# A change to a kernel

A Trainium2 kernel in raw Bass. Each change is traced through the code before it is run; then its result is given, and at the end why.

## The inputs

From the reference program:

~~~python
D_MODEL = 1024
BATCH = 1
SEQ = 512
DEPTH = 2
HEAD_DIM = 64
N_HEADS = D_MODEL // HEAD_DIM
BRANCH_WIDTH = N_HEADS * HEAD_DIM
N_MIXERS = 2
DILATED_PAIRS = ((128, 1), (512, 4), (2048, 16))
N_DIL_GROUPS = len(DILATED_PAIRS)
T5_BUCKETS = 32
T5_MAX_DISTANCE = 1024
GRID_W = 64
NA_ROWS = 8
NA_COLS = 16
NA_COL_BLOCK = 16
NA_SLAB = NA_COL_BLOCK + NA_COLS
RMS_EPS = 1e-6
NEG_INF = -1e30
N_A_LAYERS = (DEPTH + N_MIXERS - 1) // N_MIXERS
N_B_LAYERS = DEPTH // N_MIXERS
A_IN_COLS = N_DIL_GROUPS * 3 * BRANCH_WIDTH + BRANCH_WIDTH
B_IN_COLS = 4 * BRANCH_WIDTH
DEPTH_2 = 1
RWKV_HEADS = 8
RWKV_HEAD_DIM = 64
RWKV_WIDTH = RWKV_HEADS * RWKV_HEAD_DIM
DECAY_LORA = 64
ICLR_LORA = 64
GN_EPS = 64e-5
ATT_HEADS = 8
ATT_HEAD_DIM = 64
ATT_WIDTH = ATT_HEADS * ATT_HEAD_DIM
KV_LATENT = 128
IDX_HEADS = 8
IDX_HEAD_DIM = 64
TOPK_MAX = 256
Q_BLOCK = 128
NUM_BUCKETS = 32
MAX_DISTANCE = 128
NORM_EPS = 1e-6
N_SHIFT = 3 * RWKV_WIDTH + DECAY_LORA + ICLR_LORA
def setup_inputs(seed=0):
    out = dict(first_inputs(seed))
    for name, value in second_inputs(seed + 1).items():
        if name != "x":
            out[name + "_2"] = value
    return out
def setup_inputs(seed=0):
    import zlib
    import numpy as np
    out = dict(_drawn_inputs(seed))
    spreads = {}
    factors = {'norm_gain': 8.0,
     'a_q_gain': 8.0,
     'a_k_gain': 8.0,
     't5_bias': 8.0,
     'b_q_gain': 8.0,
     'b_k_gain': 8.0,
     'b_rpb': 7.016,
     'ada_b_2': 5.012,
     'norm_g_2': 4.584,
     'w2_2': 7.31,
     'a0_2': 2.811,
     'k_k_2': 49.984,
     'k_a_2': 4.95,
     'lnx_g_2': 64.0,
     'lnx_b_2': 200.0,
     'kv_norm_g_2': 24.944,
     'w_uk_2': 3.067,
     'rel_bias_2': 42.914,
     'w0_2': 3.783}
    for name, (base, spread) in spreads.items():
        noise = np.random.default_rng([zlib.crc32(name.encode()), seed]).standard_normal(out[name].shape)
        drawn = base * np.exp(spread * noise) if base else spread * noise
        out[name] = __import__('jax').numpy.asarray(drawn.astype(out[name].dtype))
    for name, factor in factors.items():
        out[name] = (out[name] * factor).astype(out[name].dtype)
    return out
~~~

## The kernel

This version passes the check below. Parts that the changes do not touch are left out, as marked.

~~~python
from contextlib import ExitStack
import numpy as np
import concourse.bass as bass
from concourse import mybir
F32 = mybir.dt.float32
F32R = mybir.dt.float32r
ALU = mybir.AluOpType
ACT = mybir.ActivationFunctionType
P = 128
SEQ = 512
D = 1024
KT = D // P
# ... lines 13 to 15 left out
EPS = 1e-6
MODS = 3 * KT
ADA_SLOTS = 3
# ... lines 19 to 25 stand in the diff
T5_BUCKETS = 32
REL = 256
A_ROWS = 9
# ... lines 29 to 36 left out
LINE = 16
# ... lines 38 to 40 left out
def shape_constants():
# ... lines 42 to 44 left out
    parts["ones"] = np.ones((P, P))
# ... lines 46 to 111 left out
    T.held = []
# ... lines 113 to 115 left out
def stage_in(nc, T, I, next_src):
    with ExitStack() as ctx:
        sb = lambda n, s: ctx.enter_context(nc.sbuf_tensor(n, s, F32))
        sem = lambda n: T.sem(n)
        ps_t = ctx.enter_context(nc.psum_tensor("si_turn", [P, 4, 512], F32))
        ps_rows = ctx.enter_context(nc.psum_tensor("si_rows", [P, 2, 512], F32))
        ps_ss = ctx.enter_context(nc.psum_tensor("si_ss", [P, 512], F32))
# ... lines 123 to 132 left out
        s_sq, s_ss, s_ln, s_eps = sem("si_sq"), sem("si_ss"), sem("si_ln"), sem("si_eps")
        sq = sb("si_sq_x", [P, KT, SEQ])
# ... lines 135 to 138 left out
        s_wh, s_wl = sem("si_w_high"), sem("si_w_low")
# ... lines 140 to 144 left out
        with nc.Block() as block:
# ... lines 146 to 182 left out
            def _(pe):
# ... lines 184 to 192 left out
                def sum_squares(j):
                    pe.wait_ge(s_add, j + 1)
                    mm = nc.tensor.matmul(ps_ss[:, :], T.ones, sq[:, 2 * j, :], start=(j == 0), stop=(j == 3))
                    if j == 3:
                        mm.then_inc(s_ss, 1)
# ... lines 198 to 215 left out
            def _(act):
# ... lines 217 to 223 left out
                def split_high(j):
                    act.wait_ge(s_w[j], 16)
                    nc.scalar.activation(T.wh[:, j, :, :], raw[:, j, :, :], ACT.Copy).then_inc(s_wh, 1)
                for k in range(KT):
                    act.wait_ge(s_kept, k + 1)
                    nc.scalar.activation(sq[:, k, :], T.X0[:, k, :], ACT.Square).then_inc(s_sq, 1)
                nc.scalar.activation(T.pair_ones_r, T.pair_ones, ACT.Copy)
                act.wait_ge(s_rowmm, 1)
                nc.scalar.activation(rows[:, 0, :], ps_rows[:, 0, :], ACT.Copy).then_inc(s_rows, 1)
                split_high(0)
                act.wait_ge(s_rowmm, 2)
                for g, w in ((0, 256), (1, 512), (2, C_REL - 512)):
                    at = slice(32 * g, 32 * g + 32)
                    nc.scalar.activation(rows[at, 1, 0:w], ps_rows[at, 1, 0:w], ACT.Copy).then_inc(s_rows, 1)
# ... lines 238 to 240 left out
                nc.scalar.activation(T.rn[:, :], ps_ss[:, :], ACT.Ln, scale=1.0 / D, bias=T.eps[:, 0:1]).then_inc(s_ln, 1)
                act.wait_ge(s_ln, 1)
                nc.scalar.activation(T.rn[:, :], T.rn[:, :], ACT.Exp, scale=-0.5).then_inc(s_ln, 1)
                act.wait_ge(s_ng, 48)
            @block.vector
            def _(dve):
                nc.vector.memset(T.eps[:, 0:1], EPS).then_inc(s_eps, 1)
                for k in range(KT):
                    dve.wait_ge(s_turn, k + 1)
                    nc.vector.tensor_copy(T.X0[:, k, :], ps_t[:, k % 4, :]).then_inc(s_kept, 1)
                    if k % 2:
                        dve.wait_ge(s_sq, k + 1)
                        nc.vector.tensor_tensor(sq[:, k - 1, :], sq[:, k - 1, :], sq[:, k, :], ALU.add).then_inc(s_add, 1)
def add_square(nc, dve, T, sq, squared, added, k):
# ... lines 255 to 257 left out
    nc.vector.tensor_tensor(T.rn[:, :], T.rn[:, :], sq[:, k % 2, :], ALU.add).then_inc(added, 1)
def split_product(nc, out, lh, ll, rh, rl, first, last):
    nc.tensor.matmul(out, lh, rl, start=first, stop=False)
    nc.tensor.matmul(out, ll, rh, start=False, stop=False)
    return nc.tensor.matmul(out, lh, rh, start=False, stop=last)
# ... lines 263 to 277 stand in the diff
    GATE = NQK
    UNITS = NQK + 1 + (2 if L.turn_v else 4)
    NR = NQK + (2 if L.turn_v else 1)
# ... lines 281 to 285 left out
    STEPS = PAIRS * ROWS
# ... lines 287 to 290 left out
    X, Y, HH, HL = L.x, L.y, T.HH, T.HL
    N_RING = NR * PAIRS + KT
    order = [("ring", n) for n in range(PRE, RING)]
    feed = {}
    for p in range(PAIRS):
        for u in range(UNITS):
            now = []
            if u < NR and NR * p + u + RING < N_RING:
                now.append(("ring", NR * p + u + RING))
            if u in L.v_after:
                now.append(("v", p, L.v_after.index(u)))
# ... lines 302 to 309 left out
    T.slot0 = (slot0 + N_RING) % RING
    def wait_split(eng, b):
        if b in place:
            eng.wait_ge(s_wl, place[b] + 1)
    def wait_slot_free(eng, b):
        if b[0] == "v":
            if b[1]:
                eng.wait_ge(s_proj, UNITS * b[1])
        elif b[0] == "next":
            eng.wait_ge(s_op, KT - RING + b[1] + 1)
        elif b[1] >= RING:
            p, u = divmod(b[1] - RING, NR)
            if p < PAIRS:
                eng.wait_ge(s_proj, UNITS * p + u + 1)
            else:
                eng.wait_ge(s_op, b[1] - RING - NR * PAIRS + 1)
    def slot_of(b):
        if b[0] == "v":
            return RING + b[2]
        return (slot0 + b[1] + (N_RING if b[0] == "next" else 0)) % RING
    def high(i):
        return wh[:, i] if i < RING else wvh[:, i - RING]
    def low(i):
# ... lines 333 to 344 left out
    with ExitStack() as ctx:
        sb = lambda n, s: ctx.enter_context(nc.sbuf_tensor(f"{name}_{n}", s, F32))
        pb = lambda n, s: ctx.enter_context(nc.psum_tensor(f"{name}_{n}", s, F32))
        rb = lambda n, s: ctx.enter_context(nc.sbuf_tensor(f"{name}_{n}", s, F32R))
        sem = lambda n: T.sem(f"{name}_{n}")
        raw = sb("w_raw", [P, RAW, KT, P])
        wh, wl = T.wh, T.wl
# ... lines 352 to 356 left out
        sq = sb("sq", [P, 2, SEQ])
        sqh, sql = rb("sq_high", [P, SEQ]), rb("sq_low", [P, SEQ])
        gtmp = sq[:, 0, :]
        rn = sb("rn", [P, SEQ])
        bias = sb("bias", [P, BH, L.bias_cols])
# ... lines 362 to 364 left out
        gains = sb("gains", [P, NQK])
        ngain = T.norm_gain[:, L.index, :]
# ... lines 367 to 371 left out
        if L.masked:
# ... lines 373 to 381 left out
            ps_mod = pb("mod", [P, 512])
            s_cin, s_ce, s_c, s_mod = sem("c_in"), sem("c_exp"), sem("c_step"), sem("mod")
            s_ada = [sem(f"ada{i}") for i in range(ADA_SLOTS)]
        ps_proj = pb("proj", [P, 2, 512])
# ... lines 386 to 391 stand in the diff
        s_hh, s_yh = sem("h_high"), sem("y_high")
        s_yl = sem("y_low")
# ... lines 394 to 400 stand in the diff
        s_sqh, s_sql = sem("sq_high"), sem("sq_low")
        s_ge, s_gs = sem("gate_exp"), sem("gate_step")
# ... lines 403 to 409 left out
        in_slot = [[u for u in range(UNITS) if L.at[u] == s] for s in range(SLOTS)]
        block = ctx.enter_context(nc.Block())
        @block.sync
        def _(sp):
# ... lines 414 to 426 left out
            for n in range(RAW, len(order)):
                sp.wait_ge(s_wl, n - RAW + 1)
                load(n)
        @block.tensor
        def _(pe):
            def sum_squares(p, u):
                n = NQK * p + u
                pe.wait_ge(s_sql, n + 1)
                if n:
                    pe.wait_ge(s_ln, n)
                nc.tensor.matmul(ps_ss[:, :], T.pair_ones_r, sql[:, :], start=True, stop=False)
# ... lines 438 to 457 stand in the diff
                        mm = nc.tensor.transpose(out[:, c * P:(c + 1) * P], vfm[:, c * P:(c + 1) * P], T.ident)
                else:
                    c = u - GATE - 1
                    if c == 0:
                        pe.wait_ge(s_wl, place["v", p, G - 1] + 1)
                    cs = slice(c * P, (c + 1) * P)
                    for k in range(KT):
                        mm = split_product(nc, out[:, 0:VW].rearrange("p (g n) -> p g n", g=G),
                                           HH[:, k, cs], HL[:, k, cs], wvh[:, :, k, :], wvl[:, :, k, :], k == 0,
                                           k == KT - 1)
                mm.then_inc(s_proj, 1)
# ... lines 469 to 475 stand in the diff
                for n, (h, bank, c0, kt, k0, w, final) in enumerate(L.score_plan[r]):
                    hp = slice(h * HD, (h + 1) * HD)
                    if shared and n == shared[2]:
                        pe.wait_ge(s_Sh, t + 1)
                    mm = nc.tensor.matmul(ps_s[:, bank, c0:c0 + w], qk[hp, p % 2, 2 * kt, r * P:(r + 1) * P],
# ... lines 481 to 504 left out
            def apply_v(t):
                p, r = divmod(t, ROWS)
                if r == 0:
                    pe.wait_ge(s_pf, UNITS * (p + 1))
# ... lines 509 to 519 left out
            def out_product(m, k):
                b = ("ring", NR * PAIRS + m)
                i = slot_of(b)
                if k == 0:
                    pe.wait_ge(s_wl, place[b] + 1)
                    if m == 0:
                        pe.wait_ge(s_pf, UNITS * PAIRS)
# ... lines 527 to 530 left out
                mm = split_product(nc, ps_proj[:, m % 2, :], wh[:, i, k, :], wl[:, i, k, :], HH[:, k, :], HL[:, k, :],
# ... lines 532 to 537 left out
            def modulate(n):
                if n == 0:
                    pe.wait_ge(s_as, MODS)
                mm = nc.tensor.matmul(ps_mod[:, n:n + 1], ada_sum[:, n // KT, n % KT * P:(n % KT + 1) * P],
# ... lines 542 to 548 stand in the diff
                    p, r = divmod(t, ROWS)
                    if t < STEPS:
                        scores(t)
                    for half in range(2):
                        slot = 2 * r + half
                        if t:
                            turn(t - 1, half)
                        if p < PAIRS - 1:
                            for u in in_slot[slot]:
                                project(p + 1, u)
                        elif t < STEPS and slot >= 2:
                            early_out(slot - 2)
                    if t:
                        apply_v(t - 1)
            def b_steps():
                for t in range(STEPS + 1):
# ... lines 565 to 570 left out
                    if p and r == 0 and t < STEPS:
                        project(p, UNITS - 1)
# ... lines 573 to 592 left out
            pe.wait_ge(s_ln, NQK * PAIRS)
            pe.wait_ge(s_acc, KT - 1)
            nc.tensor.matmul(ps_ss[:, :], T.ones, T.rn[:, :], start=True, stop=True).then_inc(s_nss, 1)
        @block.scalar
        def _(act):
# ... lines 598 to 600 left out
            def split_high(b):
# ... lines 602 to 604 left out
                nc.scalar.activation(high(slot_of(b)), raw[:, n % RAW, :, :], ACT.Copy).then_inc(s_wh, 1)
            for k in range(KT):
                act.wait_ge(s_ht, k + 1)
                nc.scalar.activation(HH[:, k, :], Y[:, k, :], ACT.Copy).then_inc(s_hh, 1)
            for b in order[:RING - PRE]:
# ... lines 610 to 613 left out
            def inv_norm(p, u):
                n = NQK * p + u
                act.wait_ge(s_ss, n + 1)
                if n:
                    act.wait_ge(s_pf, UNITS * p + u if u else UNITS * (p - 1) + NQK)
                nc.scalar.activation(rn[:, :], ps_ss[:, :], ACT.Ln, scale=1.0 / HD, bias=T.eps[:, 0:1]).then_inc(s_ln, 1)
                act.wait_ge(s_ln, n + 1)
                nc.scalar.activation(rn[:, :], rn[:, :], ACT.Exp, scale=-0.5).then_inc(s_r, 1)
            def after_projection(p, u):
                act.wait_ge(s_proj, UNITS * p + u + 1)
                if u < NQK:
                    n = NQK * p + u
                    if n >= 2:
# ... lines 627 to 633 stand in the diff
                    nc.scalar.activation(sqh[:, :], sq[:, u % 2, :], ACT.Copy).then_inc(s_sqh, 1)
                if u == GATE:
# ... lines 636 to 642 stand in the diff
                A, p, r = 2 * t + h, t // ROWS, t % ROWS
                n = P * len(L.chunks[r])
                act.wait_ge(s_l2, A + 1)
# ... lines 646 to 650 left out
                nc.scalar.activation(into[:, h, 0:n], logits[:, h, 0:n], ACT.Exp, scale=-1.0,
                                     bias=col(peak, 2 * h + 1), accum_out=col(total, h)).then_inc(s_exp, 1)
                if r == ROWS - 1 and 2 * p + h + BH < HEADS:
                    load_bias(2 * p + h + BH)
            def y_high(k):
                act.wait_ge(s_y, 4 * (k + 1))
                if k == 0:
                    act.wait_ge(s_proj, UNITS * PAIRS)
                nc.scalar.activation(HH[:, k, :], Y[:, k, :], ACT.Copy).then_inc(s_yh, 1)
            def act_normal(t, h):
# ... lines 661 to 665 left out
                nc.scalar.activation(probs[:, h, 0:n], raw_probs[:, h, 0:n], ACT.Copy, scale=col(inv, h)).then_inc(s_pn, 1)
            def keep_pt(t, h):
# ... lines 668 to 675 left out
                nc.scalar.activation(pt[:, h, 0:n, :], ps_pt[:, bank, c0:c0 + n * P].rearrange("p (c n) -> p c n", n=P),
                                     ACT.Copy).then_inc(s_pa, 1)
            def load_ada(n):
                act.dma_start(ada_w[:, n % ADA_SLOTS, :], ada[:, n // 3, n % 3, :]).then_inc(s_ada[n % ADA_SLOTS], 16)
            if L.masked:
                act.wait_ge(s_cin, 32)
                nc.scalar.activation(cact[:, :], cvec[:, :], ACT.Exp, scale=-1.0).then_inc(s_ce, 1)
# ... lines 683 to 689 left out
            def a_steps():
                for t in range(STEPS + 1):
                    p, r = divmod(t, ROWS)
                    for half in range(2):
                        slot = 2 * r + half
# ... lines 695 to 731 left out
            for m in range(KT):
# ... lines 733 to 735 left out
                if m == 0:
                    act.wait_ge(s_pf, UNITS * PAIRS)
                if m >= 3:
                    act.wait_ge(s_acc, m - 2)
                nc.scalar.activation(sq[:, m % 2, :] if m else T.rn[:, :], L.x_out[:, m, :], ACT.Square).then_inc(s_nsq, 1)
            act.wait_ge(s_nss, 1)
            nc.scalar.activation(T.rn[:, :], ps_ss[:, :], ACT.Ln, scale=1.0 / D, bias=T.eps[:, 0:1]).then_inc(s_nln, 1)
            act.wait_ge(s_nln, 1)
            nc.scalar.activation(T.rn[:, :], T.rn[:, :], ACT.Exp, scale=-0.5).then_inc(s_nr, 1)
        @block.gpsimd
        def _(pool):
            def split_low(b):
                n = place[b]
                pool.wait_ge(s_wh, n + 1)
                nc.gpsimd.tensor_tensor(low(slot_of(b)), raw[:, n % RAW, :, :], high(slot_of(b)),
                                        ALU.subtract).then_inc(s_wl, 1)
            def mask(head):
                pool.wait_ge(s_bias[head % BH], 16 * (head // BH + 1))
                if head >= BH:
                    q, h = divmod(head - BH, 2)
                    pool.wait_ge(s_l2, SLOTS * q + SLOTS - 1 + h)
# ... lines 757 to 765 stand in the diff
                if u < NQK:
                    n = NQK * p + u
                    pool.wait_ge(s_sqh, n + 1)
                    nc.gpsimd.tensor_tensor(sql[:, :], sq[:, u % 2, :], sqh[:, :], ALU.subtract).then_inc(s_sql, 1)
                for b in feed[p, u]:
                    split_low(b)
            for u in range(UNITS):
# ... lines 773 to 777 left out
            for p in range(1, PAIRS):
                for u in range(UNITS):
# ... lines 780 to 784 left out
            for k in range(KT):
                pool.wait_ge(s_yh, k + 1)
                nc.gpsimd.tensor_tensor(HL[:, k, :], Y[:, k, :], HH[:, k, :], ALU.subtract).then_inc(s_yl, 1)
            for b in order[first_free:]:
                split_low(b)
        @block.vector
        def _(dve):
# ... lines 792 to 807 stand in the diff
                    if u % 2 == 0:
                        out = qk[:, d, u, :].rearrange("p (r j) -> p r j", j=P)[:, :, ::-1]
                        v = lambda x: x.rearrange("p (r j) -> p r j", j=P)
                        nc.vector.scalar_tensor_tensor(out=out, in0=v(src), scalar=col(gains, u), in1=v(rn[:, :]),
                                                       op0=ALU.mult, op1=ALU.mult).then_inc(s_pf, 1)
                    else:
                        nc.vector.scalar_tensor_tensor(out=qk[:, d, u, :], in0=src, scalar=col(gains, u), in1=rn[:, :],
                                                       op0=ALU.mult, op1=ALU.mult).then_inc(s_pf, 1)
                elif u == GATE:
                    dve.wait_ge(s_ge, p + 1)
                    nc.vector.tensor_scalar(gtmp, gtmp, 1.0, None, ALU.add).then_inc(s_gs, 1)
                    dve.wait_ge(s_gs, 2 * p + 1)
                    nc.vector.reciprocal(gtmp, gtmp).then_inc(s_gs, 1)
                    dve.wait_ge(s_gs, 2 * p + 2)
                    nc.vector.tensor_tensor(gate[:, d, :], src, gtmp, ALU.mult).then_inc(s_pf, 1)
                elif L.turn_v:
                    dve.wait_ge(s_proj, n + 1)
                    out = vfm[:, :] if u == GATE + 1 else vt[:, d, :, :].rearrange("p c n -> p (c n)")
                    nc.vector.tensor_copy(out, src).then_inc(s_pf, 1)
                else:
                    dve.wait_ge(s_proj, n + 1)
                    nc.vector.tensor_copy(vt[:, d, u - GATE - 1, :], src[:, 0:VW]).then_inc(s_pf, 1)
# ... lines 830 to 907 left out
            def add_ada(n):
# ... lines 909 to 913 left out
                else:
                    dve.wait_ge(s_as, n - 2)
                    nc.vector.scalar_tensor_tensor(out=into, in0=rows, scalar=col(cact, n // 3), in1=into,
                                                   op0=ALU.mult, op1=ALU.add).then_inc(s_as, 1)
# ... lines 918 to 942 left out
            if L.masked:
                dve.wait_ge(s_mod, 1)
                nc.vector.tensor_tensor(T.mod[:, :], ps_mod[:, 0:MODS], adab[:, :], ALU.add)
            for m in range(KT):
                dve.wait_ge(s_op, m + 1)
                out, i0, i1 = L.reorder(L.x_out[:, m, :], ps_proj[:, m % 2, :], X[:, m, :])
                nc.vector.tensor_tensor(out, i0, i1, ALU.add).then_inc(s_xn, 1)
                if m >= 2:
                    add_square(nc, dve, T, sq, s_nsq, s_acc, m - 1)
            add_square(nc, dve, T, sq, s_nsq, s_acc, KT - 1)
def layer_a(T, I):
    L = Space()
    L.name, L.index, L.groups = "a", 0, 3
    L.w_in, L.w_out = "a_w_in", "a_w_out"
    L.x, L.y, L.x_out = T.X0, T.Y, T.Y
    L.raw, L.v_after, L.turn_v = 2, [1, 3, 5], False
    L.score_banks, L.bank_per_head = 3, False
    width = HEADS * HD
    L.w_cols = lambda i, p: ((i // 2 * 3 + i % 2) * width if i < 6 else 9 * width if i == 6
                             else ((i - 7) * 3 + 2) * width) + p * P
    L.gain_src = [((lambda g: I["a_q_gain"][0, g].rearrange("(d o) -> d o", o=1)) if t == 0 else
                   (lambda g: I["a_k_gain"][0, g].rearrange("(d o) -> d o", o=1)), g)
# ... lines 965 to 970 stand in the diff
                     (0, 2, P, 2, r * P, P, True), (1, 1, 256, 0, 256, 256, True)] for r in range(4)]
    L.bias_plan = [[((0, 1), (0, 0), 512, 0, (3 - r) * P), ((2, 2), (0, 256), 256, 512, 7 * P)] for r in range(4)]
    L.act_chunks = lambda h, n: 4
    L.turn_at = lambda h, c: (c // 4, c % 4 * P)
    L.o_at = lambda t: (1, 256 + t % 2 * P)
    L.chunks = [[(c, 0) for c in range(4)] + [(r, 1), (r, 2)] for r in range(4)]
    L.bias_ap = lambda h: bass.AP(tensor=I["scr_a"].tensor, offset=h * A_ROWS * REL,
                                  ap=[[1, P], [REL, A_ROWS], [1, P]])
# ... lines 979 to 982 left out
    L.reorder = reorder
    return L
def layer_b(T, I):
    L = Space()
    L.name, L.index, L.groups = "b", 1, 1
    L.w_in, L.w_out = "b_w_in", "b_w_out"
    L.x, L.y, L.x_out = T.Y, T.X0, T.X0
    L.raw, L.v_after, L.turn_v = 3, [], True
    L.score_banks, L.bank_per_head = 2, True
    width = HEADS * HD
    L.w_cols = lambda i, p: (0, 1, 3, 2)[i] * width + p * P
    L.gain_src = [(lambda g: I["b_q_gain"][0].rearrange("(d o) -> d o", o=1), 0),
# ... lines 995 to 1000 stand in the diff
    L.score_plan = [[(h, h, n * P, 0, k0 + n * P, P, n == w // P - 1) for n in range(w // P) for h in range(2)]
                    for k0, w in spans]
    L.bias_plan = [[((0, 1), (0, 0), w, 0, s0)] for (k0, w), s0 in zip(spans, seg0)]
    L.act_chunks = lambda h, n: 0 if h else n
    L.turn_at = lambda h, c: (h, c * P)
    L.o_at = lambda t: (t % 2, 384)
    L.chunks = [[(k0 // P + c, 0) for c in range(w // P)] for k0, w in spans]
    L.mask_plan = [(0, 256, P, 0), (256, 384, 0, 256), (640, 256, 0, 640)]
    L.bias_ap = lambda h: bass.AP(tensor=I["scr_b"].tensor, offset=h * 8 * B_Y * 8,
                                  ap=[[8, 16], [B_Y * 8, 8], [1, 384]])
# ... lines 1011 to 1014 left out
    L.reorder = reorder
    return L
class Ring:
    def __init__(self, nc, T, name, tile, blocks):
        self.slots, self.tile, self.blocks = tile.shape[1], tile, blocks
        self.sems = [T.sem(f"{name}_w{i}") for i in range(self.slots)]
        count, self.value = [0] * self.slots, []
        for n, pieces in enumerate(blocks):
            if n >= PRE:
                count[n % self.slots] += 16 * len(pieces)
            self.value.append(count[n % self.slots])
    def load(self, eng, n):
        for dst, src in self.blocks[n]:
            eng.dma_start(dst(self.tile[:, n % self.slots]), src).then_inc(self.sems[n % self.slots], 16)
    def wait(self, eng, n):
        eng.wait_ge(self.sems[n % self.slots], self.value[n])
# ... lines 1031 to 1040 left out
M_PLAN = [(kind, TILE0[kind] + j, C_COLS[kind] + j * P) for kind in ("ckv", "qi", "ki") for j in range(4 if kind == "qi" else 1)]
S_RAW = 3
W0, A0, KK, KA, RK, LG, LB, OMKA = range(8)
S_PLAN = [(kind, TILE0[kind] + j, C_COLS[kind] + j * P) for kind in ("q", "wdad", "pr", "pk", "pv")
          for j in range(1 if kind == "wdad" else 4)]
def modulated_projections(nc, T, I):
    X, HH, HL = T.X0, T.HH, T.HL
    with ExitStack() as ctx:
        sb = lambda n, s: ctx.enter_context(nc.sbuf_tensor(f"m_{n}", s, F32))
        pb = lambda n, s: ctx.enter_context(nc.psum_tensor(f"m_{n}", s, F32))
        sem = lambda n: T.sem(f"m_{n}")
        rb = lambda n, s: ctx.enter_context(nc.sbuf_tensor(f"m_{n}", s, F32R))
        wt = sb("wt", [P, 6, KT, P])
        wh, wl = T.wh, T.wl
        wwi, wit = sb("wwi", [P, KT, 8]), sb("wit", [8, SEQ])
        wwh, wwl = rb("wwi_high", [P, KT, 8]), rb("wwi_low", [P, KT, 8])
        ht_own = sb("ht", [P, 2, SEQ])
        ht = lambda k: T.Y[:, 2 + k, :] if k < KT - 2 else ht_own[:, k - KT + 2, :]
        ng = T.norm_gain[:, 2, :]
        scl = sb("scl", [P, LINE])
        sq = sb("sq", [P, 1, SEQ])
# ... lines 1062 to 1076 stand in the diff
        plan = [(kind, tile) for kind, tile, _ in M_PLAN]
        for kind, _, c0 in M_PLAN:
            if kind == "ki":
# ... lines 1080 to 1083 left out
        ring = Ring(nc, T, "m", wt, blocks)
        NU = len(plan)
        slot0 = T.slot0
        slot = lambda u: (slot0 + u) % RING
        T.slot0 = (slot0 + NU) % RING
# ... lines 1089 to 1091 left out
        def _(sp):
            for n in range(PRE, len(blocks)):
                ring.load(sp, n)
# ... lines 1095 to 1101 left out
                sp.dma_start(T.wraw[:, u, :, :], w_in[:, :, c0:c0 + P]).then_inc(T.s_wr[u], 16)
            for h in range(8):
                sp.dma_start(T.table[:, h, :], bass.AP(tensor=I["scr_c"].tensor, offset=h * C_REL,
# ... lines 1105 to 1110 stand in the diff
                    for k in range(KT):
                        mm = split_product(nc, ps_wi[0:8, :], wwh[:, k, :], wwl[:, k, :], HH[:, k, :], HL[:, k, :], k == 0,
                                           k == KT - 1)
                    mm.then_inc(s_wip, 1)
                if u == WI_AT + 1:
                    pe.wait_ge(s_wit, 1)
                    for i in range(4):
                        mm = nc.tensor.transpose(ps_mod[:, 32 + 8 * i:40 + 8 * i], wit[:, i * P:(i + 1) * P],
                                                 T.ident[0:8, 0:8])
# ... lines 1120 to 1136 stand in the diff
                ring.wait(act, u)
                if u >= RING:
                    act.wait_ge(s_proj, u - RING + 1)
# ... lines 1140 to 1152 stand in the diff
            for u, (kind, tile) in enumerate(plan):
                if u >= 1 and u - 1 + RING < NU:
# ... lines 1155 to 1161 stand in the diff
                    act.wait_ge(s_nln, 1)
                    nc.scalar.activation(rn[:, :], rn[:, :], ACT.Exp, scale=-0.5).then_inc(s_lr, 1)
            for j in range(PRE):
                act.wait_ge(T.s_wr[j], 16)
                act.wait_ge(s_proj, NU - RING + j + 1)
                nc.scalar.activation(wh[:, slot(NU + j), :, :], T.wraw[:, j, :, :], ACT.Copy).then_inc(s_wh, 1)
        @block.gpsimd
        def _(pool):
            def split_low(u):
# ... lines 1171 to 1179 stand in the diff
            nc.gpsimd.tensor_tensor(wwl[:, :, :], wwi[:, :, :], wwh[:, :, :], ALU.subtract).then_inc(s_wi, 1)
            for u in range(RING, NU + PRE):
                split_low(u)
        @block.vector
        def _(dve):
            nc.vector.scalar_tensor_tensor(out=scl[:, 0:KT], in0=T.mod[:, KT:2 * KT], scalar=1.0, in1=ng,
                                           op0=ALU.add, op1=ALU.mult).then_inc(s_modk, 1)
            dve.wait_ge(s_modk, 1)
# ... lines 1188 to 1197 stand in the diff
                if u == WI_AT:
                    dve.wait_ge(s_wip, 1)
                    nc.vector.tensor_copy(v(wit[:, :])[:, :, ::-1], v(ps_wi[0:8, :])).then_inc(s_wit, 1)
# ... lines 1201 to 1207 stand in the diff
                                                   op1=ALU.mult).then_inc(s_take, 1)
                elif kind == "qi":
                    dve.wait_ge(s_proj, u + 1)
                    nc.vector.tensor_copy(v(out)[:, :, ::-1], v(src)).then_inc(s_take, 1)
                else:
                    dve.wait_ge(s_proj, u + 1)
                    nc.vector.tensor_copy(out, src).then_inc(s_take, 1)
TOPK = 128
REMOVED = -3e38
def sparse_attention(nc, T, I):
    QI, KI, Q, LAT = TILE0["qi"], TILE0["ki"], TILE0["q"], TILE0["ckv"]
    AH, HP = 8, 4
    STEPS = 4 * HP
    index = [(i, j) for i in range(1, 4) for j in range(HP)]
    NI = len(index)
    ROUNDS = TOPK // 8
    with ExitStack() as ctx:
        sb = lambda n, s: ctx.enter_context(nc.sbuf_tensor(f"s_{n}", s, F32))
        pb = lambda n, s: ctx.enter_context(nc.psum_tensor(f"s_{n}", s, F32))
        sem = lambda n: T.sem(f"s_{n}")
# ... lines 1228 to 1233 left out
        wh, wl = T.wh, T.wl
        now, before = sb("now", [P, 2, SEQ]), T.Y[:, 2:4, :]
# ... lines 1236 to 1243 left out
        ps_s, ps_pt = pb("scores", [P, 2, 512]), pb("turned", [P, 2, 512])
        ps_o = pb("o", [P, 2, 512])
        s_kv, s_kvk = sem("kv"), sem("kv_kept")
        s_ix, s_rl, s_sc = sem("index"), sem("relu"), sem("score")
# ... lines 1248 to 1251 left out
        s_mu, s_onemu, s_wh, s_wl = sem("mu"), sem("one_minus_mu"), sem("w_high"), sem("w_low")
        s_wr = T.s_wr
        s_proj, s_pt_k, s_mix, s_zero = sem("projected"), sem("parts_kept"), sem("mixed"), sem("zero")
        w_in = I["w_in_2"][0].rearrange("(k p) n -> p k n", p=P)
        plan = S_PLAN
        NU = len(plan)
        slot0 = T.slot0
        slot = lambda u: (slot0 + u) % RING
        T.slot0 = (slot0 + NU) % RING
        issue = [3] * (NI - 1) + [7]
        rest, slots = NU * KT - sum(issue), 2 * STEPS + 1
# ... lines 1263 to 1369 left out
        def _(act):
# ... lines 1371 to 1375 left out
            def take(u):
# ... lines 1377 to 1382 left out
                else:
# ... lines 1384 to 1390 left out
                    nc.scalar.activation(before[:, n % 2, 1:SEQ], src[:, 0:SEQ - 1], ACT.Copy,
                                         scale=col(mu, tile)).then_inc(s_pt_k, 1)
# ... lines 1393 to 1490 left out
        def _(dve):
            done = 0
# ... lines 1493 to 1525 left out
            def soft_peak(t, h):
                i, j = divmod(t, HP)
                w = (i + 1) * P
                if i == 0:
                    bias = table[:, 2 * j + h, 512 - w:512]
                else:
                    dve.wait_ge(s_bm, 2 * (t - HP) + h + 1)
                    bias = bm[:, h, 0:w]
# ... lines 1534 to 1568 left out
def recurrent(nc, T, I, next_src):
# ... lines 1570 to 1573 left out
    STEPS = [("mt", "s"), ("m0", "v"), ("nt", "v"), ("pq", "v"), ("bt", "s"), ("kt", "s"), ("z1", "s"), ("vt", "s"),
# ... lines 1575 to 1581 left out
    BANKS = 4
# ... lines 1583 to 1586 left out
    with ExitStack() as ctx:
        sb = lambda n, s: ctx.enter_context(nc.sbuf_tensor(f"r_{n}", s, F32))
        pb = lambda n, s: ctx.enter_context(nc.psum_tensor(f"r_{n}", s, F32))
        sem = lambda n: T.sem(f"r_{n}")
# ... lines 1591 to 1600 left out
        wl, vec = T.rwl, T.rvec
# ... lines 1602 to 1612 left out
        s_take = {"v": sem("taken_v"), "s": sem("taken_s")}
# ... lines 1614 to 2028 left out
        def _(dve):
# ... lines 2030 to 2075 left out
            def take(p, i, half):
# ... lines 2077 to 2085 left out
                done = s_take["v"]
# ... lines 2087 to 2161 left out
def merge(nc, T, I, out):
    X, HH, HL, Y = T.X0, T.HH, T.HL, T.Y
    BANKS = 6
    with ExitStack() as ctx:
        sb = lambda n, s: ctx.enter_context(nc.sbuf_tensor(f"f_{n}", s, F32))
        pb = lambda n, s: ctx.enter_context(nc.psum_tensor(f"f_{n}", s, F32))
        sem = lambda n: T.sem(f"f_{n}")
# ... lines 2169 to 2171 left out
        high = lambda b: wh3 if b % RING == PRE else T.wh[:, b % RING]
        low = lambda b: wl3 if b % RING == PRE else T.wl[:, b % RING]
# ... lines 2174 to 2179 left out
        sq, rn = sb("sq", [P, 2, SEQ]), sb("rn", [P, LINE])
# ... lines 2181 to 2183 left out
        ps = [pb(f"p{n}", [P, 512]) for n in range(BANKS)]
# ... lines 2185 to 2187 left out
        s_proj, s_exp, s_step, s_take = sem("projected"), sem("exp"), sem("step"), sem("taken")
        s_y, s_m = sem("gated"), sem("merged")
        s_wh, s_wl, s_yh, s_yl, s_mh, s_ml = (
            sem(n) for n in ("w_high", "w_low", "y_high", "y_low", "merged_high", "merged_low"))
        s_acc = sem("squares_added")
        s_norm = [sem("normal_dve"), sem("normal_act")]
        s_sq, s_ss, s_ln, s_r, s_o, s_turn, s_tok = (
            sem(n) for n in ("sq", "ss", "ln", "r", "o", "turned", "token_major"))
# ... lines 2196 to 2200 left out
        blocks, plan = [], []
# ... lines 2202 to 2216 left out
        ring = Ring(nc, T, "f", wt, blocks)
# ... lines 2218 to 2404 left out
def build(nc, I, out):
# ... lines 2406 to 2408 left out
    with ExitStack() as ctx:
        sb = lambda n, s: ctx.enter_context(nc.sbuf_tensor(n, s, F32))
        T = Space()
        T.held = []
        def sem(name):
            T.held.append(nc.alloc_semaphore(name=name))
            return T.held[-1]
        T.sem = sem
        T.stored = nc.alloc_semaphore(name="stored")
        T.s_kvw, T.s_tab = nc.alloc_semaphore(name="kv_weights"), nc.alloc_semaphore(name="rel_table")
        T.s_scr = nc.alloc_semaphore(name="tables_stored")
        T.s_rvec = nc.alloc_semaphore(name="rwkv_vectors")
        T.s_wr = [nc.alloc_semaphore(name=f"sparse_w{i}") for i in range(S_RAW)]
        T.consts = sb("consts", [P, CONST_COLS["all"][1]])
        part = lambda n: T.consts[:, CONST_COLS[n][0]:CONST_COLS[n][0] + CONST_COLS[n][1]]
        T.ident, T.ones, T.pair_ones = part("ident"), part("ones"), part("pair_ones")
        T.X0, T.Y = sb("X0", [P, KT, SEQ]), sb("Y", [P, KT, SEQ])
        T.HH, T.HL = (ctx.enter_context(nc.sbuf_tensor(n, [P, KT, SEQ], F32R)) for n in ("h_high", "h_low"))
        ctx.enter_context(nc.sbuf_tensor("edge", [P, LINE // 2], F32, side="right"))
        rings = ctx.enter_context(ExitStack())
        ring = lambda name, slots: rings.enter_context(nc.sbuf_tensor(name, [P, slots, KT, P], F32R, side="right"))
        T.wh, T.wl = ring("w_high", RING), ring("w_low", RING)
        T.slot0 = 0
        T.pair_ones_r = ctx.enter_context(nc.sbuf_tensor("pair_ones_r", [P, P], F32R))[:, :]
        T.eps = sb("eps", [P, LINE])
        T.norm_gain = sb("norm_gain", [P, 4, KT])
        T.rn = sb("rn", [P, SEQ])
        T.mod_lines = sb("mod", [P, 2 * LINE])
        T.mod, T.wi = T.mod_lines[:, 0:MODS], sb("wi", [P, 2 * LINE])
        T.causal = part("causal")
# ... lines 2439 to 2448 left out
        with nc.sbuf_tensor("rwkv_in", [P, C_SHIFTED, SEQ], F32) as rw, \
                nc.sbuf_tensor("rwkv_w", [P, 512], F32) as T.rwl, nc.sbuf_tensor("rwkv_vec", [P, 8, 4], F32) as T.rvec:
            T.rw = rw
            with nc.sbuf_tensor("sparse_in", [P, C_TILES - C_SHIFTED, SEQ], F32) as sp_in, \
                    nc.sbuf_tensor("sparse_table", [P, 8, 512], F32) as T.table, \
                    nc.sbuf_tensor("sparse_w_raw", [P, S_RAW, KT, P], F32) as T.wraw:
# ... lines 2455 to 2480 left out
~~~

## The check

Each version is built for the chip and then run in the instruction-level simulator with its race detector on. The run must end, and the outputs must be finite and agree with the reference within bounds. A version can fail by a data race, a semaphore race, a deadlock, NaN or inf, wrong values, a read of memory that it has not written, or a refusal by the build. The simulator fills memory that was never written with NaN and refuses most reads of bytes that still belong to an earlier tile.

## Change 1, to the kernel above

~~~diff
--- before.py
+++ after.py
@@ -19,7 +19,6 @@
 BH = 3
 RING = 3
 PRE = 2
-HALF = KT // 2
 NEG = -1e30
 HUGE = 3e38
 LN_EXP_SET = "natural_log_exp_and_others"
@@ -263,15 +262,18 @@
 def first_block(I, L, j):
     w_in = I[L.w_in][0].rearrange("(k p) n -> p k n", p=P)
     return w_in[:, :, L.w_cols(j, 0):L.w_cols(j, 0) + P]
-def first_product(nc, pe, out, lh, ll, T, high, low):
+def first_two(pe, matmul, outs, high, low, T, s_hh, s_low, done):
     for k in range(KT):
-        pe.wait_ge(high, k + 1)
-        nc.tensor.matmul(out, ll[:, k, :], T.HH[:, k, :], start=(k == 0), stop=False)
-        nc.tensor.matmul(out, lh[:, k, :], T.HH[:, k, :], start=False, stop=False)
+        pe.wait_ge(s_hh, k + 1)
+        for out, wh, wl in zip(outs, high, low):
+            matmul(out, wl[:, k, :], T.HH[:, k, :], start=(k == 0), stop=False)
+            matmul(out, wh[:, k, :], T.HH[:, k, :], start=False, stop=False)
     for k in range(KT):
-        pe.wait_ge(low[k // HALF], k % HALF + 1)
-        mm = nc.tensor.matmul(out, lh[:, k, :], T.HL[:, k, :], start=False, stop=(k == KT - 1))
-    return mm
+        pe.wait_ge(s_low, k + 1)
+        for out, wh in zip(outs, high):
+            mm = matmul(out, wh[:, k, :], T.HL[:, k, :], start=False, stop=(k == KT - 1))
+            if k == KT - 1:
+                mm.then_inc(done, 1)
 def attention_layer(nc, T, I, L):
     G = L.groups
     NQK = 2 * G
@@ -386,6 +388,10 @@
         ps_s = pb("scores", [P, L.score_banks, 512])
         ps_pt = pb("turned", [P, 2, 512])
         ps_ss = pb("ss", [P, 512])
+        bank_of = lambda n: L.head_banks[n] if n < UNITS else n % 2
+        proj_bank = lambda n: ps_s[:, bank_of(n) - 2, :] if bank_of(n) >= 2 else ps_proj[:, bank_of(n), :]
+        bank_user = lambda n: max(m for m in range(n) if bank_of(m) == bank_of(n))
+        head_in_scores = max(n for n in range(UNITS) if bank_of(n) >= 2) + 1
         s_small = sem("gains_in")
         s_w = [sem(f"w{i}") for i in range(RAW)]
         s_wh, s_wl = sem("w_high"), sem("w_low")
@@ -394,7 +400,7 @@
         s_bias = [sem(f"bias{i}") for i in range(BH)]
         s_bm = sem("bias_masked")
         s_nsq, s_nss, s_nln, s_nr, s_ht = sem("nsq"), sem("nss"), sem("nln"), sem("nr"), sem("ht")
-        s_low = [sem("h_low_pool"), sem("h_low_dve")]
+        s_low = sem("h_low")
         s_g, s_acc = sem("gains_ready"), sem("squares_added")
         s_proj, s_pf = sem("projected"), sem("proj_free")
         s_sq, s_ss, s_ln, s_r = sem("squared"), sem("sum_sq"), sem("ln"), sem("r")
@@ -438,20 +444,20 @@
                 nc.tensor.matmul(ps_ss[:, :], T.pair_ones_r, sqh[:, :], start=False, stop=True).then_inc(s_ss, 1)
             def project(p, u):
                 n = UNITS * p + u
-                if n >= 2:
-                    pe.wait_ge(s_pf, n - 1)
-                out = ps_proj[:, n % 2, :]
+                if bank_of(n) in [bank_of(m) for m in range(n)]:
+                    pe.wait_ge(s_pf, bank_user(n) + 1)
+                out = proj_bank(n)
                 if u < NR:
                     b = ("ring", NR * p + u)
                     wait_split(pe, b)
                     i = slot_of(b)
-                    if n == 0:
-                        mm = first_product(nc, pe, out, wh[:, i], wl[:, i], T, s_hh, s_low)
-                    for k in range(KT if n else 0):
+                    for k in range(KT):
                         mm = split_product(nc, out, wh[:, i, k, :], wl[:, i, k, :], HH[:, k, :], HL[:, k, :], k == 0,
                                            k == KT - 1)
-                        if k == 3 and 1 <= u <= NQK:
+                        if p and k == 3 and 1 <= u <= NQK:
                             sum_squares(p, u - 1)
+                        if p == 0 and (u, k) in L.squares_at:
+                            sum_squares(0, L.squares_at.index((u, k)))
                 elif L.turn_v:
                     pe.wait_ge(s_pf, UNITS * p + NQK + 2)
                     for c in range(4):
@@ -469,7 +475,7 @@
             def scores(t):
                 p, r = divmod(t, ROWS)
                 if r == 0:
-                    pe.wait_ge(s_pf, UNITS * p + NQK)
+                    pe.wait_ge(s_pf, UNITS * p + NQK if p else head_in_scores)
                 if t:
                     pe.wait_ge(s_l2, 2 * t)
                 shared = [n for n, piece in enumerate(L.score_plan[r]) if piece[1] == 2]
@@ -542,7 +548,10 @@
                                       T.ones[:, 0:1], start=True, stop=True)
                 if n == MODS - 1:
                     mm.then_inc(s_mod, 1)
-            for u in range(UNITS):
+            slots = [slot_of(("ring", u)) for u in range(2)]
+            first_two(pe, nc.tensor.matmul, [proj_bank(u) for u in range(2)], [wh[:, i] for i in slots], [wl[:, i] for i in slots],
+                      T, s_hh, s_low, s_proj)
+            for u in range(2, UNITS):
                 project(0, u)
             def a_steps():
                 for t in range(STEPS + 1):
@@ -627,7 +636,7 @@
                         act.wait_ge(s_sql, n - 1)
                     if p and u == 0:
                         act.wait_ge(s_pf, UNITS * (p - 1) + GATE + 1)
-                    nc.scalar.activation(sq[:, u % 2, :], ps_proj[:, (UNITS * p + u) % 2, :], ACT.Square).then_inc(s_sq, 1)
+                    nc.scalar.activation(sq[:, u % 2, :], proj_bank(UNITS * p + u), ACT.Square).then_inc(s_sq, 1)
                     act.wait_ge(s_sq, n + 1)
                     if n:
                         act.wait_ge(s_ss, n)
@@ -636,7 +645,7 @@
                     if p:
                         act.wait_ge(s_pf, UNITS * (p - 1) + GATE + 1)
                     act.wait_ge(s_sql, NQK * p + NQK - 1)
-                    nc.scalar.activation(gtmp, ps_proj[:, (UNITS * p + u) % 2, :], ACT.Exp, scale=-1.0).then_inc(s_ge, 1)
+                    nc.scalar.activation(gtmp, proj_bank(UNITS * p + u), ACT.Exp, scale=-1.0).then_inc(s_ge, 1)
                 for b in feed[p, u]:
                     split_high(b)
             def exps(t, h):
@@ -757,9 +766,6 @@
                 for c0, w, r0, m0 in L.mask_plan:
                     nc.gpsimd.tensor_tensor(bias[:, head % BH, c0:c0 + w], raw_bias[:, head % BH, r0:r0 + w],
                                             T.band[:, m0:m0 + w], ALU.add).then_inc(s_bm, 1)
-            for k in range(HALF):
-                pool.wait_ge(s_hh, k + 1)
-                nc.gpsimd.tensor_tensor(HL[:, k, :], Y[:, k, :], HH[:, k, :], ALU.subtract).then_inc(s_low[0], 1)
             for b in order[:RING - PRE]:
                 split_low(b)
             def after_unit(p, u):
@@ -792,16 +798,16 @@
             for k in range(KT):
                 nc.vector.scalar_tensor_tensor(out=Y[:, k, :], in0=X[:, k, :], scalar=col(ngain, k),
                                                in1=T.rn[:, :], op0=ALU.mult, op1=ALU.mult).then_inc(s_ht, 1)
-            for k in range(HALF, KT):
+            for k in range(KT):
                 dve.wait_ge(s_hh, k + 1)
-                nc.vector.tensor_tensor(HL[:, k, :], Y[:, k, :], HH[:, k, :], ALU.subtract).then_inc(s_low[1], 1)
+                nc.vector.tensor_tensor(HL[:, k, :], Y[:, k, :], HH[:, k, :], ALU.subtract).then_inc(s_low, 1)
             dve.wait_ge(s_small, 16 * 2 * NQK)
             for n in range(0, NQK, 2):
                 nc.vector.tensor_scalar(col(gains, n), col(gains, n), HD ** -0.5, None, ALU.mult).then_inc(s_g, 1)
             dve.wait_ge(s_g, G)
             def take(p, u):
                 n = UNITS * p + u
-                src = ps_proj[:, n % 2, :]
+                src = proj_bank(n)
                 d = p % 2
                 if u < NQK:
                     dve.wait_ge(s_r, NQK * p + u + 1)
@@ -965,6 +971,8 @@
                   for g in range(3) for t in range(2)]
     L.at = [0, 0, 1, 2, 3, 3, 4, 5, 6, 6, 7]
     L.masked = False
+    L.squares_at = [(2, 5), (3, 3), (4, 2), (5, 1), (6, 1), (6, 6)]
+    L.head_banks = [0, 1, 2, 3, 4, 0, 1, 2, 3, 1, 0]
     L.bias_cols, L.max_cols = A_BIAS, 768
     L.score_plan = [[(0, 0, 0, 0, 0, 256, False), (1, 2, 256, 1, r * P, P, False), (1, 2, 384, 2, r * P, P, False),
                      (0, 0, 256, 0, 256, 256, False), (1, 1, 0, 0, 0, 256, False), (0, 2, 0, 1, r * P, P, False),
@@ -995,6 +1003,8 @@
                   (lambda g: I["b_k_gain"][0].rearrange("(d o) -> d o", o=1), 0)]
     L.at = [0, 2, 4, 6, 7]
     L.masked = True
+    L.squares_at = [(2, 5), (3, 4)]
+    L.head_banks = [0, 1, 2, 3, 0]
     L.bias_cols, L.raw_cols, L.max_cols = B_MASK, 384, 384
     spans = [(0, 256), (0, 384), (P, 384), (256, 256)]
     seg0 = [0, 256, 256, 640]
@@ -1062,15 +1072,15 @@
         rn = sb("rn", [P, SEQ])
         latg = sb("latg", [P, 1])
         ps_mod, ps_wi = pb("mod", [P, 512]), pb("wi", [P, 512])
-        ps = pb("proj", [P, 2, 512])
+        ps = pb("proj", [P, 4, 512])
         ps_ss = pb("ss", [P, 512])
         s_wip, s_wit = sem("wi_product"), sem("wi_kept")
         s_latg, s_wwi = sem("latent_gain"), sem("wwi")
         s_mod, s_modk = sem("mod"), sem("mod_kept")
         s_nln, s_ht = sem("lat_ln"), sem("ht")
-        s_low = [sem("h_low_pool"), sem("h_low_dve")]
+        s_low = sem("h_low")
         s_proj, s_take = sem("projected"), sem("taken")
-        s_hf, s_hh, s_wh, s_wl, s_wi = sem("h_full"), sem("h_high"), sem("w_high"), sem("w_low"), sem("wwi_split")
+        s_hh, s_wh, s_wl, s_wi = sem("h_high"), sem("w_high"), sem("w_low"), sem("wwi_split")
         s_lsq, s_lss, s_lr = sem("lat_sq"), sem("lat_ss"), sem("lat_r")
         w_in = I["w_in_2"][0].rearrange("(k p) n -> p k n", p=P)
         blocks = []
@@ -1105,6 +1115,8 @@
                                                        ap=[[1, P], [1, 512]])).then_inc(T.s_tab, 16)
         @block.tensor
         def _(pe):
+            first_two(pe, nc.tensor.matmul, [ps[:, u, :] for u in range(2)], [wh[:, slot(u)] for u in range(2)],
+                      [wl[:, slot(u)] for u in range(2)], T, s_hh, s_low, s_proj)
             for u in range(NU):
                 if u == WI_AT:
                     pe.wait_ge(s_wi, 2)
@@ -1120,17 +1132,17 @@
                     mm.then_inc(s_mod, 1)
                 if u >= PRE:
                     pe.wait_ge(s_wl, u - PRE + 1)
-                if u >= 2:
-                    pe.wait_ge(s_take, u - 1)
-                if u == 0:
-                    mm = first_product(nc, pe, ps[:, 0, :], wh[:, slot(0)], wl[:, slot(0)], T, s_hh, s_low)
-                for k in range(KT if u else 0):
-                    mm = split_product(nc, ps[:, u % 2, :], wh[:, slot(u), k, :], wl[:, slot(u), k, :], HH[:, k, :],
+                if u >= 4:
+                    pe.wait_ge(s_take, u - 3)
+                if u < PRE:
+                    continue
+                for k in range(KT):
+                    mm = split_product(nc, ps[:, u % 4, :], wh[:, slot(u), k, :], wl[:, slot(u), k, :], HH[:, k, :],
                                        HL[:, k, :], k == 0, k == KT - 1)
+                    if u == PRE and k == 3:
+                        pe.wait_ge(s_lsq, 1)
+                        nc.tensor.matmul(ps_ss[:, :], T.ones, sq[:, 0, :], start=True, stop=True).then_inc(s_lss, 1)
                 mm.then_inc(s_proj, 1)
-                if plan[u][0] == "ckv":
-                    pe.wait_ge(s_lsq, 1)
-                    nc.tensor.matmul(ps_ss[:, :], T.ones, sq[:, 0, :], start=True, stop=True).then_inc(s_lss, 1)
         @block.scalar
         def _(act):
             def split_high(u):
@@ -1140,13 +1152,7 @@
                 nc.scalar.activation(wh[:, slot(u), :, :], ring.at(u), ACT.Copy).then_inc(s_wh, 1)
             for k in range(KT):
                 act.wait_ge(s_ht, k + 1)
-                hk, shift = ht(k), T.mod[:, k:k + 1]
-                if k >= HALF:
-                    nc.scalar.activation(HH[:, k, :], hk, ACT.Identity, bias=shift).then_inc(s_hh, 1)
-                    continue
-                nc.scalar.activation(hk, hk, ACT.Identity, bias=shift).then_inc(s_hf, 1)
-                act.wait_ge(s_hf, k + 1)
-                nc.scalar.activation(HH[:, k, :], hk, ACT.Copy).then_inc(s_hh, 1)
+                nc.scalar.activation(HH[:, k, :], ht(k), ACT.Identity, bias=T.mod[:, k:k + 1]).then_inc(s_hh, 1)
             split_high(2)
             act.wait_ge(s_wwi, 16)
             nc.scalar.activation(wwh[:, :, :], wwi[:, :, :], ACT.Copy).then_inc(s_wi, 1)
@@ -1155,7 +1161,7 @@
                     split_high(u - 1 + RING)
                 if kind == "ckv":
                     act.wait_ge(s_proj, u + 1)
-                    nc.scalar.activation(sq[:, 0, :], ps[:, u % 2, :], ACT.Square).then_inc(s_lsq, 1)
+                    nc.scalar.activation(sq[:, 0, :], ps[:, u % 4, :], ACT.Square).then_inc(s_lsq, 1)
                     act.wait_ge(s_lss, 1)
                     act.wait_ge(s_ht, KT)
                     nc.scalar.activation(rn[:, :], ps_ss[:, :], ACT.Ln, scale=1.0 / P, bias=T.eps[:, 0:1]).then_inc(s_nln, 1)
@@ -1171,9 +1177,6 @@
                 pool.wait_ge(s_wh, u - PRE + 1)
                 nc.gpsimd.tensor_tensor(wl[:, slot(u), :, :], ring.at(u) if u < NU else T.wraw[:, u - NU, :, :],
                                         wh[:, slot(u), :, :], ALU.subtract).then_inc(s_wl, 1)
-            for k in range(HALF):
-                pool.wait_ge(s_hh, k + 1)
-                nc.gpsimd.tensor_tensor(HL[:, k, :], ht(k), HH[:, k, :], ALU.subtract).then_inc(s_low[0], 1)
             for u in range(PRE, RING):
                 split_low(u)
             pool.wait_ge(s_wi, 1)
@@ -1188,10 +1191,10 @@
             for k in range(KT):
                 nc.vector.scalar_tensor_tensor(out=ht(k), in0=X[:, k, :], scalar=col(scl, k), in1=T.rn[:, :],
                                                op0=ALU.mult, op1=ALU.mult).then_inc(s_ht, 1)
-            for k in range(HALF, KT):
+            for k in range(KT):
                 dve.wait_ge(s_hh, k + 1)
                 nc.vector.scalar_tensor_tensor(out=HL[:, k, :], in0=ht(k), scalar=T.mod[:, k:k + 1], in1=HH[:, k, :],
-                                               op0=ALU.add, op1=ALU.subtract).then_inc(s_low[1], 1)
+                                               op0=ALU.add, op1=ALU.subtract).then_inc(s_low, 1)
             dve.wait_ge(s_latg, 16)
             v = lambda a: a.rearrange("p (r j) -> p r j", j=P)
             for u, (kind, tile) in enumerate(plan):
@@ -1201,7 +1204,7 @@
                 if u == WI_AT + 1:
                     dve.wait_ge(s_mod, 1)
                     nc.vector.tensor_copy(T.wi[:, :], ps_mod[:, 32:64])
-                src, out = ps[:, u % 2, :], T.tile(tile)
+                src, out = ps[:, u % 4, :], T.tile(tile)
                 if kind == "ckv":
                     dve.wait_ge(s_lr, 1)
                     nc.vector.scalar_tensor_tensor(out=out, in0=src, scalar=latg[:, 0:1], in1=rn[:, :], op0=ALU.mult,
~~~

### Trace

1. Hunks in order.
- `HALF` goes.
- `first_product` becomes `first_two`: units 0 and 1 interleaved over k, `done` raised twice.
- Attention layers: `bank_of`, `proj_bank`, `bank_user` and `head_in_scores` put head units (p = 0) also into `ps_s`.
- `s_low` becomes one semaphore.
- `project`: a new bank wait, and `sum_squares` placed by `squares_at` for p = 0.
- `scores` waits `head_in_scores` at t = 0.
- PE calls `first_two`, then `project(0, u)` from 2.
- Two ACT reads and the DVE `take` use `proj_bank`.
- The Pool HL loop goes; DVE makes all eight HL blocks.
- `squares_at` and `head_banks` are set for both layers.
- `modulated_projections`: `ps` has 4 banks, `s_hf` goes, `first_two` comes first, `continue` for u < PRE, the latent sum of squares moves to u = 2, k = 3, ACT writes HH directly, DVE makes all HL.

2. PSUM space. Layer A: proj 2 + scores 3 + turned 2 + ss 1 = 8. Layer B: mod 1 + 2 + 2 + 2 + 1 = 8, unchanged. m: mod 1, wi 1, proj 4, ss 1 = 7. All fit in 8 banks.

3. Does `first_two` keep two groups intact? The outputs are banks 0 and 1. At k = 0 each bank gets `start=True` on its own wl product; the PSUM page says a start clears only its own bank. Unit 0's k = 7 product raises `s_proj` to 1, unit 1's to 2, and matmuls complete in program order. Ring block 3 overwrites slot 0 of the layer after `s_proj` >= 1, when unit 0 has made its last read. Both weight blocks come from the earlier stage: `wait_split` waits only if `b in place`, and `order` starts at PRE = 2.

4. Layer A banks: UNITS = 6+1+4 = 11, list [0,1,2,3,4,0,1,2,3,1,0]. Units 2, 3, 4 are first users. n = 5: user 0, wait `s_pf` 1. n = 6: user 1, wait 2. n = 7: user 2, wait 3. n = 8: user 3, wait 4. n = 9 (bank 1): user 6, wait 7. n = 10: user 5, wait 6. n = 11 gives bank 1, user 9, wait 10; n = 12 gives bank 0, user 10, wait 11. Each `take` raises `s_pf` once. ACT's Square precedes `s_r`, and the gate Exp precedes `s_ge`, so the DVE count covers the ACT reads as well.

5. Layer B: UNITS = 5, list [0,1,2,3,0]. n = 4 waits 1, and the turn_v branch waits `s_pf` 4 for vfm. n = 5: bank 1, user 1, wait 2. n = 6: bank 0, user 4, wait 5. The parity matches the unchanged later units.

6. Can scores overwrite head data? A: `head_in_scores` = 8 + 1 = 9, covering units 2, 3, 4, 7, 8 and the six qk takes. B: 4, covering units 2 and 3 and NQK = 2. The wait precedes every score matmul at t = 0. Later pairs use only banks 0 and 1. `out_product` starts behind `s_pf` UNITS*PAIRS.

7. Do the delayed squares deadlock in A? The order of the head calls of `inv_norm` is left out, so both places next to `after_projection` are tried.
- `sum_squares(0,0)` at (2,5): needs `s_sql` 1, from ACT after `s_proj` 1. PE u = 2 needs only block 2, split before the units.
- ACT unit 1's sqh copy waits `s_ss` 1, met at (2,5). Block 3 is in feed[0,0], already issued.
- (3,3): `s_sql` 2, `s_ln` 1. Block 4, feed[0,1], follows unit 1's sqh copy.
- (4,2): `s_sql` 3. Block 5 follows ACT unit 2, which needs `s_ss` 2 from (3,3).
- (5,1): `s_sql` 4, `s_ln` 3. Block 6 follows ACT unit 3, needing `s_ss` 3 from (4,2).
- (6,1): `s_sql` 5 needs `s_proj` 5 and `s_ss` 4. `s_ln` 4 needs `s_pf` 3, and take 2 rests on `s_r` 3.
- (6,6): `s_sql` 6 needs `s_proj` 6 and `s_ss` 5 from (6,1); `s_ln` 5 needs `s_pf` 4. None of it needs unit 6 finished.
With `inv_norm(0,u-1)` before or after `after_projection(0,u)` the chain advances. Unit 9's wait on 7 needs take 5, whose squares are at (6,6), earlier.

8. B: (2,5) needs `s_sql` 1; (3,4) needs `s_sql` 2 and `s_ln` 1. PE u = 3 needs block 3 from feed[0,0]. The gate waits `s_sql` 1 before overwriting sq[:, 0]. All u in both lists are below NR (7 and 4), so no entry is skipped.

9. HL. DVE waits `s_hh` k+1, which implies `s_ht` k+1, so its own write of Y[k] is complete before it is read back. PE waits one counter with a single incrementer, so the count names the block. Pool's late HL writes sit behind `s_yh`, behind `s_proj`, behind PE's reads. Nothing printed still waits on an element of the old list.

10. m: values. For k < 4 ACT formerly shifted ht in place; now HH = ht + mod, and HL = (ht + mod) - HH with the same operands for every k. ht is no longer shifted, and both readers add the shift themselves. No printed line reads `s_hf` or a shifted ht.

11. m: banks. PE u = 4 writes bank 0 after `s_take` 1, and u = 5 writes bank 1 after 2. ACT and DVE both use u % 4. `s_proj` still rises in unit order.

12. m: does the moved latent square close a cycle? ACT at u = 0 squares after `s_proj` 1, then waits `s_lss` 1. PE reaches u = 2, k = 3 needing `s_wl` 1 for block 2, whose `split_high(2)` is before ACT's loop and whose Pool split needs nothing later. Block 3 is needed only at u = 3. DVE's ckv take waits `s_lr`, from ACT after `s_lss`.

13. The wi path crosses this. PE at u = WI_AT + 1 waits `s_wit` 1 before its products; DVE raises it at its own u = WI_AT. With WI_AT = 0 DVE does it before the ckv take; with WI_AT >= 2 PE reaches its `s_wit` wait after u = 2, so `s_lss` is already raised. With WI_AT = 1 DVE would sit in take 0 on `s_lr` while PE at u = 2 waited on `s_wit` ahead of k = 3: a cycle. The value of WI_AT is in left-out lines, so this stays open and is not charged as a found fault. `s_wi` 2 itself comes from ACT before its loop and Pool after block 2, so it never blocks.

14. Weighing. Banks, counts, flags and operands close in both layers. The riskiest new access is a head unit in a score bank, closed by `pe.wait_ge(s_pf, UNITS * p + NQK if p else head_in_scores)`. The remaining danger is a hang in the modulated projections for one value of an unseen constant. The forecast is a pass, with deadlock as the alternative.

Verdict before the run: it passes the check (chance of passing: 77 in 100).

### Result

The version passed the check. It also gave the right result on a Trainium2 chip.

## Why change 1 passed

A near version deadlocked:

~~~text
DeadlockException: Deadlock detected!
simulate(): machine quiescent with 26 timeline(s) still parked — deadlock:
  core 0 I-284: parked on SemWait { wait: SyncWait { sync_type: semaphore, id: 112, ant_name: Some("a_w_low"), wait_mode: sem_ge_imm, wait_value: Some(9), wait_reg: None }, receive_overhead_ns: 0 }
  core 0 I-4641: parked on SemWait { wait: SyncWait { sync_type: semaphore, id: 131, ant_name: Some("a_sum_sq"), wait_mode: sem_ge_imm, wait_value: Some(5), wait_reg: None }, receive_overhead_ns: 4 }
[cut]
~~~

From that version to this one:

~~~diff
--- before.py
+++ after.py
@@ -389,6 +389,8 @@
         ps_pt = pb("turned", [P, 2, 512])
         ps_ss = pb("ss", [P, 512])
-        proj_bank = lambda n: ps_s[:, n % 2, :] if n in (2, 3) else ps_proj[:, n % 2, :]
-        bank_user = lambda n: n - 4 if n in (4, 5) else n - 2
+        bank_of = lambda n: L.head_banks[n] if n < UNITS else n % 2
+        proj_bank = lambda n: ps_s[:, bank_of(n) - 2, :] if bank_of(n) >= 2 else ps_proj[:, bank_of(n), :]
+        bank_user = lambda n: max(m for m in range(n) if bank_of(m) == bank_of(n))
+        head_in_scores = max(n for n in range(UNITS) if bank_of(n) >= 2) + 1
         s_small = sem("gains_in")
         s_w = [sem(f"w{i}") for i in range(RAW)]
@@ -443,5 +445,5 @@
             def project(p, u):
                 n = UNITS * p + u
-                if n >= 4:
+                if bank_of(n) in [bank_of(m) for m in range(n)]:
                     pe.wait_ge(s_pf, bank_user(n) + 1)
                 out = proj_bank(n)
@@ -474,5 +476,5 @@
                 p, r = divmod(t, ROWS)
                 if r == 0:
-                    pe.wait_ge(s_pf, UNITS * p + NQK if p else 6 if UNITS > 6 else UNITS - 1)
+                    pe.wait_ge(s_pf, UNITS * p + NQK if p else head_in_scores)
                 if t:
                     pe.wait_ge(s_l2, 2 * t)
@@ -971,4 +973,5 @@
     L.masked = False
     L.squares_at = [(2, 5), (3, 3), (4, 2), (5, 1), (6, 1), (6, 6)]
+    L.head_banks = [0, 1, 2, 3, 4, 0, 1, 2, 3, 1, 0]
     L.bias_cols, L.max_cols = A_BIAS, 768
     L.score_plan = [[(0, 0, 0, 0, 0, 256, False), (1, 2, 256, 1, r * P, P, False), (1, 2, 384, 2, r * P, P, False),
@@ -1002,4 +1005,5 @@
     L.masked = True
     L.squares_at = [(2, 5), (3, 4)]
+    L.head_banks = [0, 1, 2, 3, 0]
     L.bias_cols, L.raw_cols, L.max_cols = B_MASK, 384, 384
     spans = [(0, 256), (0, 384), (P, 384), (256, 256)]
~~~

The weakest place is layer A's head. `sum_squares(0, 4)` now sits at `(6, 1)`, inside unit 6's product loop, so everything PE waits on before that loop must be reachable without it.

The rule is in the code. `take` for unit 4 waits `s_r` 5, which needs `s_ss` 5, and only the fifth `sum_squares` raises `s_ss` to 5.

In the near version unit 6 used bank 0, last used by unit 4 (`n - 2`). `project` therefore waited for `s_pf` 5 first, closing a cycle on PE itself. The message agrees: I-4641 is parked on `a_sum_sq` at 5. It is likely an ACT wait, either in `inv_norm(0, 4)` or before unit 5's `sqh` copy. The `a_w_low` wait at 9 is likely a load further downstream.

Here `L.head_banks = [0, 1, 2, 3, 4, 0, 1, 2, 3, 1, 0]` gives unit 6 bank 1, last used by unit 1. `pe.wait_ge(s_pf, bank_user(n) + 1)` then asks for only 2, and `s_ss` 2 comes from `(3, 3)`. `s_pf` 7 is first asked by unit 9, after `(6, 6)` has issued the last squares.

The trace in hindsight. The forecast was right. Step 4 (unit 6: "user 1, wait 2") together with step 7 decided it. Step 4 lists the waits and step 7 tests the squares' chain, but unit 6's own bank wait is not named as what would close the cycle. One false phrase, in step 7: "needs `s_sql` 1, from ACT". The Pool subtract raises `s_sql`, after ACT's `s_sqh`; the order holds. Step 7 also rested on the left-out head order of `inv_norm`, tried both ways. Step 13 rested on the unseen `WI_AT`. Its cycle for 1 follows from the printed waits, so the clean run settles that the value is not 1.

To carry over. When work that frees a buffer is moved inside a later product loop of an in-order engine, check that the bank wait ahead of that loop does not need a count which only the moved work can lead to.
